# A change to a kernel

A Trainium2 kernel in raw Bass. Each change is traced through the code before it is run; then its result is given, and at the end why.

## The inputs

From the reference program:

~~~python
D_MODEL = 1024
BATCH = 1
SEQ = 512
DEPTH = 2
GRID_W = 64
CTX_LEN = 256
HEAD_DIM = 64
EPS = 1e-6
HG_HEADS = 4
HG_DK = 64
HG_DV = 64
HG_WIDTH = HG_HEADS * HG_DK
HG_CHUNK = 64
SWA_HEADS = 6
SWA_KV_HEADS = 2
SWA_GROUP = SWA_HEADS // SWA_KV_HEADS
SWA_WINDOW = 128
SWA_BLOCK = 128
ROPE_BASE = 10000.0
NAT_HEADS = 6
NAT_ROWS = 8
NAT_COLS = 16
NAT_QCOLS = 16
NAT_SLAB = 32
MIX_WIDTH = HG_WIDTH + SWA_HEADS * HEAD_DIM + NAT_HEADS * HEAD_DIM
PROJ_SPLITS = (HG_WIDTH,) * 5 + (SWA_HEADS * HEAD_DIM, SWA_KV_HEADS * HEAD_DIM, SWA_KV_HEADS * HEAD_DIM) + (NAT_HEADS * HEAD_DIM,) * 3
PROJ_WIDTH = sum(PROJ_SPLITS)
PEER_HEADS = 8
PEER_NKEYS = 128
PEER_EXPERTS = PEER_NKEYS * PEER_NKEYS
PEER_DK = 256
PEER_TOPK = 16
PEER_BLOCK = 128
kernel_name = "hybrid_hgrn2_swa_natten_peer_dit"
_drawn_inputs = setup_inputs
def setup_inputs(seed: int = 0) -> dict:
    key = jax.random.key(seed)
    ks = jax.random.split(key, 19)
    D = D_MODEL
    def n(k, shape, s):
        return jax.random.normal(k, shape, jnp.float32) * s
    return {
        "x": n(ks[0], (BATCH, SEQ, D), 1.0),
        "c": n(ks[1], (BATCH, D), 1.0),
        "ctx": n(ks[2], (BATCH, CTX_LEN, D), 1.0),
        "c_ctx": n(ks[3], (D,), 1.0),
        "w_mod": n(ks[4], (DEPTH, D, 6 * D), 0.5 * D ** -0.5),
        "b_mod": n(ks[5], (DEPTH, 6 * D), 0.01),
        "norm_mix_w": 1.0 + n(ks[6], (DEPTH, D), 0.02),
        "norm_ffn_w": 1.0 + n(ks[7], (DEPTH, D), 0.02),
        "w_in": n(ks[8], (DEPTH, D, PROJ_WIDTH), D ** -0.5),
        "hgrn_lb_logits": n(ks[9], (2, DEPTH, HG_WIDTH), 0.5),
        "hgrn_norm_w": 1.0 + n(ks[10], (DEPTH, HG_WIDTH), 0.02),
        "swa_sink": n(ks[11], (DEPTH, SWA_HEADS), 1.0),
        "nat_rpb": n(ks[12], (DEPTH, NAT_HEADS, 2 * NAT_ROWS - 1, 2 * NAT_COLS - 1), 0.5),
        "w_out": n(ks[13], (DEPTH, MIX_WIDTH, D), MIX_WIDTH ** -0.5),
        "peer_wq": n(ks[14], (DEPTH, D, PEER_HEADS * PEER_DK), D ** -0.5),
        "peer_subkeys": n(ks[15], (DEPTH, PEER_HEADS, 2, PEER_NKEYS, PEER_DK // 2), (PEER_DK // 2) ** -0.5),
        "peer_u": n(ks[16], (DEPTH, PEER_EXPERTS, D), D ** -0.5),
        "peer_v": n(ks[17], (DEPTH, PEER_EXPERTS, D), 0.5),
        "final_norm_w": 1.0 + n(ks[18], (D,), 0.02),
    }
def setup_inputs(seed=0):
    import zlib
    import numpy as np
    out = dict(_drawn_inputs(seed))
    spreads = {}
    factors = {'b_mod': 3.154,
     'norm_mix_w': 6.19,
     'norm_ffn_w': 12.89,
     'hgrn_lb_logits': 6.305,
     'hgrn_norm_w': 7.176,
     'swa_sink': 8.0,
     'nat_rpb': 3.878,
     'final_norm_w': 8.366}
    for name, (base, spread) in spreads.items():
        noise = np.random.default_rng([zlib.crc32(name.encode()), seed]).standard_normal(out[name].shape)
        drawn = base * np.exp(spread * noise) if base else spread * noise
        out[name] = __import__('jax').numpy.asarray(drawn.astype(out[name].dtype))
    for name, factor in factors.items():
        out[name] = (out[name] * factor).astype(out[name].dtype)
    return out
~~~

## The kernel

This version passes the check below. Parts that the changes do not touch are left out, as marked.

~~~python
import numpy as np
import concourse.bass as bass
from concourse import mybir
from contextlib import ExitStack, contextmanager
D = 1024
P = 128
KD = D // P
CTX, SEQ, DEPTH = 256, 512, 2
TOK = CTX + SEQ
NB = TOK // P
CB = CTX // P
GRID_W, GRID_H = 64, SEQ // 64
# ... lines 13 to 32 left out
def first_block(layer):
    return 0 if layer < DEPTH - 1 else CB
# ... lines 35 to 71 left out
    buf, prev, last = [], [], {}
# ... lines 73 to 78 left out
        last[j] = r
# ... lines 80 to 89 left out
        base, outer = self.n, self.term
# ... lines 91 to 95 left out
def build(nc, d, out):
    with ExitStack() as ctx:
# ... lines 98 to 103 left out
        ident = sb("ident", [P, P])
# ... lines 105 to 125 left out
        def view(start, *dims):
            size = int(np.prod(dims))
            assert start + size <= ARENA
            names = "abcde"[:len(dims)]
            spec = " ".join(names)
            flat = arena[:, start:start + size]
            if len(dims) == 1:
                return flat
            return flat.rearrange(f"p ({spec}) -> p {spec}", **dict(zip(names, dims)))
        bT = small[:, 0:64].rearrange("p (n s) -> p n s", s=2)
        nw = small[:, 64:64 + 16].rearrange("p (n k) -> p n k", n=2)
# ... lines 137 to 151 left out
        mix = view(6144, NB, D)
        hgF = view(12288, 6, TOK)
        hvg = view(16896, NB, 512)
        W = 19968
# ... lines 156 to 164 left out
        Sh = view(W2 + 11 * TOK + NB * 64, NB, 64)
        Fd = view(W2 + 12 * TOK, NB)
# ... lines 167 to 170 left out
        rr = view(W + 3072, NB, 4)
        CST = ARENA - 1344
        masks = arena[:, CST:CST + 512].bitcast(U8).rearrange("p (d l t) -> p d l t", d=2, l=LEVELS + 1)
        cosT = view(CST + 512, 4, 32)
        sinT = view(CST + 640, 4, 32)
        swam = view(CST + 768, 2, P)
        natm = view(CST + 1024, GRID_W)
        hnw = view(CST + 1088, 256)
        Q12 = 12288
        q12 = view(Q12, 12 * TOK)
# ... lines 181 to 188 stand in the diff
        biast = [view(4 * TOK + i * 512, 512) for i in range(2)]
        mixT = view(0, KD, TOK)
        FIRST = 8
        LATE = {l: MOD_TILES - FIRST + (FIRST if l + 1 < DEPTH else 0) for l in range(DEPTH)}
        bT1 = view(33804, 16, 2)
        nw1 = view(33836, KD)
        def late_col(j):
            return (j // 3) * D + TW * (1 + j % 3)
        def late_at(l, m):
            each = LATE[l] // 4
            dr = m // each % 2
            return slice(32 * dr, 32 * dr + 2), 6144 + m // (2 * each) * 2 * D + late_col(m % each)
        def late_runs(l, m0):
            res = []
            for m in range(8):
                b = 4 + late_at(l, m0 + m)[0].start // 32
                if res and res[-1][0] == b:
                    res[-1][2] = 2 * m + 2
                else:
                    res.append([b, 2 * m, 2 * m + 2])
            return res
        def late_row(l, m):
            parts, at = late_at(l, m)
            return arena[parts, at:at + TW]
        def bias_row(l, i):
            parts, _ = late_at(l, 8 + i)
            at = 6144 + 4 * D + late_col(i % 4)
            return arena[parts, at:at + TW]
# ... lines 217 to 291 left out
        hx = [nc.dram_tensor(f"hx{i}", (PK * P * PASS, 1), F32).ap() for i in range(2)]
# ... lines 293 to 295 left out
        PS = [ctx.enter_context(nc.psum_tensor(f"PS{i}", [P, 1024], F32)) for i in range(4)]
        bank = [PS[i // 2][:, 512 * (i % 2):512 * (i % 2) + 512] for i in range(8)]
# ... lines 298 to 326 left out
            def end(name):
                stage_end(eng, tally, name)
# ... lines 329 to 336 left out
        def _(sp):
            tally = {"tiles": 0}
            def stream(src, count, width=TILE_F, dense=None):
                base = tally["tiles"]
                def four(i, first):
                    for sl in range(SLOTS):
                        if dense is not None and not isinstance(i, int):
                            sp.wait_ge(s["down_done"], i * SLOTS + (dense * PK + sl - SLOTS + 1))
                        elif not first:
                            sp.wait_ge(s["slot_free"], i * SLOTS + (base + sl - SLOTS + 1))
                        sp.dma_start(ring[:, sl, 0:width],
                                     src[bass.ds(i * SLOTS + sl, 1), :, 0:width].rearrange("o p f -> p (o f)")
                                     ).then_inc(w_ready[sl], 16)
# ... lines 350 to 361 left out
                tally["tiles"] += count
            def tiles(src, first, end):
                for j in range(first, end):
                    n = tally["tiles"]
                    if n >= SLOTS:
                        sp.wait_ge(s["slot_free"], n - SLOTS + 1)
                    sp.dma_start(ring[:, n % SLOTS, :], src[j]).then_inc(w_ready[n % SLOTS], 16)
                    tally["tiles"] += 1
            def products(l, f):
                base, q = tally["tiles"], tally.setdefault("products", 0)
# ... lines 372 to 407 left out
                tally["tiles"] += PK + WQ_TILES
                tally["products"] = q + 1
            for l in range(DEPTH):
# ... lines 411 to 421 left out
                sp.wait_ge(s["hT_act"], NB * (l + 1) + 2 * sum((NB - first_block(m)) // 2 for m in range(l + 1)))
                sp.wait_ge(s["hT_dve"], NB * (l + 1) + 2 * sum((NB - first_block(m)) // 2 for m in range(l + 1)))
# ... lines 424 to 427 left out
        def _(pool):
            t = {}
            end = staged(pool, t)
            def const(dst, src):
                pool.dma_start(dst, src).then_inc(s["consts_in"], 16)
# ... lines 433 to 442 left out
            for l in range(DEPTH):
# ... lines 444 to 446 left out
                for dst, src in ((bT, d["bT"][l]), (nw, d["nw"][l]),
# ... lines 448 to 451 left out
                    pool.dma_start(dst, src).then_inc(s["layer_in"], 16)
                if l + 1 < DEPTH:
                    pool.dma_start(arena[:, 33804:33836], d["bT"][l + 1][:, 0:32]).then_inc(s["next_in"], 16)
                    pool.dma_start(nw1, d["nw"][l + 1][:, 0:KD]).then_inc(s["next_in"], 16)
                for i in range(8):
                    pool.dma_start(bias_row(l, i), d["bgate"][l:l + 1, i * TW:(i + 1) * TW].broadcast_to([2, TW])
                                   ).then_inc(s["bias_row_in"], 16)
# ... lines 459 to 465 left out
                nb = NB - fb
                incl, excl = Bx[:, :, 1:P + 1], Bx[:, :, 0:P]
                with pool.Fori(0, 2) as pr:
                    for dr in range(2):
# ... lines 470 to 472 left out
                        for lv in range(1, LEVELS):
# ... lines 474 to 478 left out
                            before, after_ = lv_halves(excl[:, fb:], lv)
                            ref = after_[:, :, :, 0:1].broadcast_to([P, nb, P // (2 * H), H])
                            pool.tensor_tensor(dl, ref, il if dr == 0 else before, ALU.subtract)
# ... lines 482 to 493 stand in the diff
                    pool.wait_ge(s["bias_used"], wait_value)
                    for r2 in range(2):
                        x0 = NAT_ROWS - 1 - (2 * qb + r2)
# ... lines 497 to 499 left out
                def masked(h, qb):
                    pool.wait_ge(s[f"bias_in{qb % 2}"], h * 64 + (32 * (qb // 2) + 32 + 16 * nbase))
                    bt = biast[qb % 2].rearrange("p (r c) -> p r c", c=GRID_W)
                    pool.tensor_tensor(bt, bt, natm.unsqueeze(1).broadcast_to([P, 8, GRID_W]), ALU.add
# ... lines 504 to 527 left out
                def take_activations(n, b, ks):
                    src, at = hx[(b - f0) // 2], eA[:, b % 2]
# ... lines 530 to 622 left out
                for r, (b, k) in enumerate(order):
# ... lines 624 to 628 left out
                    while homes and r >= due[homes[0][0] + 6]:
                        c, dst, src = homes.pop(0)
                        pool.wait_ge(s["gfull"], dn * PK + c)
                        pool.dma_start(dst, src).then_inc(s["gate_in"], 16)
# ... lines 633 to 650 left out
            for i, b in enumerate((NB - 2, NB - 1, CB, CB + 1)):
                pool.wait_ge(s["fin_ready"], i + 1)
                pool.dma_start(out[(b - CB) * P:(b - CB + 1) * P, :], xo[:, i, :]).then_inc(s[f"fin_out{i % 2}"], 16)
# ... lines 654 to 678 left out
        def items(l, tiles):
            fb, res = first_block(l), []
            for t in tiles:
                if t < 3 or t >= 9:
                    for m in range(2):
                        if fb and query_only(t, m):
                            res.append(("feat", t, (m, fb * P, TOK)))
                        else:
                            res += [("feat", t, (m, at, at + 384)) for at in (0, 384)]
# ... lines 688 to 693 stand in the diff
            at = at_item - own[0]
            return [0] * (at == min(1, late)) + [1] * (at == late)
        def evacuate(op, item, ps):
            kind, tl, part = item
            if kind == "tok":
                b = part
                dst = (hvg[:, b, (tl - 3) * TW:(tl - 2) * TW] if tl < 5 else
                       sqk[:, b, (tl - 5) * TW:(tl - 4) * TW] if tl < 7 else
# ... lines 702 to 708 left out
            for e in range(2):
                if ft < 3:
                    base = (6 + 2 * ft + e) * TOK
                    dst = q12[0:64, base + at:base + end_]
                else:
                    base = (2 + 2 * (ft - 3) + e) * TOK
                    dst = k8[0:64, base + at:base + end_]
# ... lines 716 to 718 left out
        def _(pe):
            t = {"tiles": 0, "items": 0}
            end = staged(pe, t)
            def slot(sl):
# ... lines 723 to 728 stand in the diff
                    n = at_item + t["items"]
                    first_of = at_item == 0 or its[at_item - 1][1] != tl
                    last_of = at_item + 1 == len(its) or its[at_item + 1][1] != tl
                    if n >= 4:
                        pe.wait_ge(s["ev_dve" if n % 2 else "ev_act"], (n - 4) // 2 + 1)
                    g = t["tiles"]
                    if tl == 0:
                        w = slot(g % SLOTS)
                        pe.wait_ge(w_ready[g % SLOTS], 16 * (g // SLOTS + 1))
                        m, at, end_ = part
                        for k in range(KD):
                            mm = pe.matmul(bank[n % 4][:, 0:end_ - at], w[:, k, m * P:(m + 1) * P],
                                           hT[:, k, at:end_], start=(k == 0), stop=(k == KD - 1))
                    else:
                        def product(k, w, h, start=False, stop=False):
                            if kind == "feat":
                                m, at, end_ = part
                                return pe.matmul(bank[n % 4][:, 0:end_ - at], w[:, m * P:(m + 1) * P], h[:, k, at:end_],
                                                 start=start, stop=stop)
                            return pe.matmul(bank[n % 4][:, 0:TW], h[:, k, part * P:(part + 1) * P], w, start=start, stop=stop)
                        if tl == 1 and first_of:
                            t["split"] = t.get("split", 0) + 4
                            pe.wait_ge(s["h_lo"], t["split"])
                        for half in range(2):
                            j = half_at(l, tl) + half
                            if first_of:
                                pe.wait_ge(s["w_lo"], j + 1)
                            for h in (h_high, h_low):
                                for k in range(HALF_K):
                                    mm = product(HALF_K * half + k, w_high[:, j % HALVES, k, :], h,
                                                 start=(half == 0 and h is h_high and k == 0))
                            if last_of:
                                mm.then_inc(s["w_used"], 1)
                        for k in range(KD):
                            mm = product(k, w_low[:, g % SLOTS, k, :], h_high, stop=(k == KD - 1))
                    mm.then_inc(s["proj_done"], 1)
                    if last_of:
# ... lines 766 to 771 stand in the diff
                for i in range(nblk):
                    n = base + i
                    pe.wait_ge(s["xn_ready"], n + 1)
                    if n >= 2:
                        pe.wait_ge(s["hT_act"], n - 1)
                        pe.wait_ge(s["hT_dve"], n - 1)
                    for k in range(KD):
                        mm = pe.transpose(bank[2 * (n % 2) + k // 4][:, (k % 4) * P:(k % 4 + 1) * P],
                                          t["xn"][i % 2][:, k * P:(k + 1) * P], ident[:, :])
                    mm.then_inc(s["xT_done"], 1)
                t["norm"] = base + nblk
            def attention(l, first, staged_before):
                us = flow(l)
                def scores(i):
                    kind, head, j = us[i]
                    if i == 0:
                        pe.wait_ge(s["rope_ready"], 4 * (l + 1))
# ... lines 789 to 826 left out
            for l in range(DEPTH):
# ... lines 828 to 836 left out
                    t["tiles"] += FIRST
# ... lines 838 to 855 left out
                            g = t["tiles"] + m
# ... lines 857 to 908 left out
                t["tiles"] += LATE[l]
                end(f"hg{l}")
                pe.wait_ge(s["late_taken"], 2 + (l + 1) * LATE[0] - l * (LATE[0] - LATE[1]))
                for n in range(LATE[l] * 2 - 16):
                    parts, at = late_at(l, n // 2 if n < 16 else n // 2 + 8)
                    at += n % 2 * P
                    mm = pe.transpose(bank[4 + parts.start // 32][:, 2 * n:2 * n + 2], arena[parts, at:at + P],
                                      ident[parts, parts])
# ... lines 917 to 935 stand in the diff
                end(f"attn{l}")
                mb, base = t.get("mixb", 0), t.get("y", 0)
                def turn(i):
                    if mb + i >= 1:
                        pe.wait_ge(s["mixT_used"], 2 * (mb + i))
                    for k in range(KD):
                        mm = pe.transpose(bank[k // 4][:, (k % 4) * P:(k % 4 + 1) * P],
                                          mix[:, fb + i, k * P:(k + 1) * P], ident[:, :])
# ... lines 944 to 947 left out
                for i, b in enumerate(range(fb, NB)):
# ... lines 949 to 965 left out
                t["tiles"] += 4
# ... lines 967 to 985 left out
                        g = t["tiles"] + j
# ... lines 987 to 1004 left out
                for f in gathered_passes(l):
                    after, meet = norm_after(l, f), queries_at(l, f)
# ... lines 1007 to 1011 left out
                        t["tiles"] += WQ_TILES
# ... lines 1013 to 1051 left out
                    t["tiles"] = base + meet * SLOTS
# ... lines 1053 to 1064 left out
                    t["tiles"] = base + PK + WQ_TILES
# ... lines 1066 to 1095 left out
                        pe.wait_ge(w_ready[sl], i * 16 + 16 * (t["tiles"] // SLOTS + 1))
# ... lines 1097 to 1141 left out
                    t["tiles"] += PK
# ... lines 1143 to 1145 left out
        def _(act):
            t = {"items": 0, "tiles": 0}
# ... lines 1148 to 1173 left out
            def norm(blocks, src, nidx, bufs, dst):
                norm_scales(blocks, src, bufs)
                norm_columns(blocks, nidx, dst)
            def high_of_h():
                act.wait_ge(s["hT_act"], t["norm"])
                act.wait_ge(s["hT_dve"], t["norm"])
                act.activation(hS[:, 0], hP, ACT.Copy).then_inc(s["h_hi"], 1)
            def high_of_tile(l, tl, half):
                g, j = tile_at(t["tiles"], l, tl), half_at(l, tl) + half
                if half == 0:
                    act.wait_ge(w_ready[g % SLOTS], 16 * (g // SLOTS + 1))
                if j >= HALVES:
# ... lines 1186 to 1191 stand in the diff
                    n, tl = at_item + t["items"], it[1]
                    if n % 2 == 0:
# ... lines 1194 to 1199 stand in the diff
                t["items"] += len(its)
            def attention(l, first):
                us = flow(l)
                def exps(i):
                    kind, head, j = us[i]
                    w = width(kind, j)
                    act.wait_ge(s["max_ready"], first + (i + 1))
# ... lines 1207 to 1213 left out
                def evac(i):
# ... lines 1215 to 1218 left out
                    act.activation(PT[i % 2][:, 0:w], PS[2][:, 0:w], ACT.Copy).then_inc(s["pt_ready"], 1)
# ... lines 1220 to 1232 left out
            for l in range(DEPTH):
# ... lines 1234 to 1244 left out
                for i in range(0, KD, 2):
                    act.activation(h_high[:, i:i + 2, :], hT[:, i:i + 2, :], ACT.Copy).then_inc(s["h_hi"], 1)
# ... lines 1247 to 1250 left out
                with link.loop(2, 4 if l else 2) as pr:
                    own = slice(fb * P, TOK)
                    for dr in range(2):
# ... lines 1254 to 1267 left out
                        def take_late(j):
# ... lines 1269 to 1271 left out
                            act.activation(arena[32 * dr:32 * dr + 2, bass.ds(pr * (2 * D) + at, TW)],
                                           bank[6 + m % 2][0:2, 0:TW], ACT.Copy).then_inc(s["late_taken"], 1)
# ... lines 1274 to 1295 left out
                        act.activation(KhT, PS[0][:, 0:TOK], ACT.Copy).then_inc(s["st_kht"], 1)
# ... lines 1297 to 1299 left out
                for half in range(2):
                    high_of_tile(l, 5, half)
                act.wait_ge(s["ro_ms"], l + 1)
                link(act.activation(rr[:, fb:, :], rr[:, fb:, :], ACT.Ln))
                act.activation(rr[:, fb:, :], rr[:, fb:, :], ACT.Exp, scale=-0.5).then_inc(s["ro_r"], 1)
                act.wait_ge(s["ro_garg"], l + 1)
# ... lines 1306 to 1325 stand in the diff
                end(f"attn{l}")
                base = t.get("mixb", 0)
                for i, b in enumerate(range(fb, NB)):
                    act.wait_ge(s["mixT_done"], base + i + 1)
                    act.activation(mixT[:, 0:4, b * P:(b + 1) * P], bank[0].rearrange("p (k t) -> p k t", t=P),
                                   ACT.Copy).then_inc(s["mixT_used"], 1)
# ... lines 1332 to 1335 left out
                t["tiles"] += (FIRST if l == 0 else 0) + LATE[l] + IN_TILES + OUT_TILES
                def take_scores(h):
                    act.wait_ge(s["s_done"], 8 * t.get("pass", 0) + h + 1)
                    act.activation(sc[:, h].rearrange("p a b -> p (a b)"), bank[4 + h % 2], ACT.Copy).then_inc(s["s_used"], 1)
                def queries():
                    ps_ = t.get("pass", 0)
                    for n in range(2 * WQ_TILES):
                        act.wait_ge(s["pq_done"], 16 * ps_ + n + 1)
                        act.activation(qP[:, n % 8, :], bank[n % 4][:, 0:PASS], ACT.Copy).then_inc(s["pq_used"], 1)
# ... lines 1345 to 1357 left out
                for f in gathered_passes(l):
                    after, meet, weights = norm_after(l, f), queries_at(l, f), gates_at(l, f)
# ... lines 1360 to 1362 left out
                        t["tiles"] += WQ_TILES
# ... lines 1364 to 1366 left out
                    def high_gathered(i, c, queried, first=False):
# ... lines 1368 to 1372 left out
                        act.activation(wS[:, 2 * (c % 2) * (per == 1), :], ring[:, c % SLOTS, 0:D], ACT.Copy).then_inc(s["xu_hi"], 1)
# ... lines 1374 to 1429 left out
                    t["tiles"] += PK + WQ_TILES
                    t["products"] = t.get("products", 0) + 1
                    end(f"up{l}{f}")
                for b0 in (NB - 2,):
# ... lines 1434 to 1463 left out
                    t0 = t["tiles"]
                    sb_ = sum(split_rows(m) for m in range(l)) * PK
                    def v_high(i, c, first=False):
# ... lines 1467 to 1470 left out
                        act.activation(wS[:, 2 * (c % 2), :], ring[:, sl, D:2 * D], ACT.Copy).then_inc(s["v_hi"], 1)
                    def step(i, c, first=False, last=False):
# ... lines 1473 to 1481 left out
                        act.activation(gS_[:, 2 * (c % 2), :], gel[2 + c % 2], ACT.Copy).then_inc(s["g_hi"], 1)
# ... lines 1483 to 1493 left out
                    t["tiles"] += PK
# ... lines 1495 to 1504 left out
        def _(dve):
            t = {"items": 0, "tiles": 0}
            end = staged(dve, t)
            link = Chain(dve, s["dve_chain"])
            def norm_variance(blocks):
# ... lines 1510 to 1512 left out
                dve.tensor_scalar(ss[:, 0:n], ss[:, 0:n], 1.0 / D, EPS, ALU.mult, ALU.add).then_inc(s["var_ready"], 1)
            def norm_rows(i, src, bufs):
# ... lines 1515 to 1518 left out
                dve.tensor_scalar(bufs[i % 2], src[:, i, :], rs[:, i:i + 1], None, ALU.mult).then_inc(s["xn_ready"], 1)
# ... lines 1520 to 1528 left out
            def norm(blocks, src, nidx, bufs, dst, begun=False):
                if not begun:
                    norm_variance(blocks)
                    norm_rows(0, src, bufs)
                for i, b in enumerate(blocks):
                    if i + 1 < len(blocks):
                        norm_rows(i + 1, src, bufs)
                    norm_columns(i, b, nidx, dst)
                t["norm"] = t.get("norm", 0) + len(blocks)
            def low_of_h():
# ... lines 1539 to 1541 left out
                dve.tensor_tensor(hS[:, 1], hP, hS[:, 0].bitcast(F32), ALU.subtract).then_inc(s["h_lo"], 1)
            def low_of_tile(l, tl, half):
                g, j = tile_at(t["tiles"], l, tl), half_at(l, tl) + half
                dve.wait_ge(s["w_hi"], j + 1)
                dve.tensor_tensor(w_low[:, g % SLOTS, half * HALF_K:(half + 1) * HALF_K, :].rearrange("p k c -> p (k c)"),
# ... lines 1547 to 1554 stand in the diff
                        dve.wait_ge(s["proj_done"], n + 1)
                        evacuate(dve.tensor_copy, it, bank[n % 4]).then_inc(s["ev_dve"], 1)
# ... lines 1557 to 1562 stand in the diff
                dve.tensor_scalar(qst[0:64, at:], q12[0:64, head * TOK + at:head * TOK + TOK], HD ** -0.5, None, ALU.mult
                                  ).then_inc(s["q_staged"], 1)
            def attention(l, first, nat_n):
                us, turns = flow(l), heads_in_turn()
                def pre(i):
                    (kind, head, j), c = us[i], slice(i % 4, i % 4 + 1)
                    w, S = width(kind, j), PS[i % 2]
                    dve.wait_ge(s["scores_done"], first + (i + 1))
                    if kind == "swa" and j >= 0:
                        edges = ([(0, CTX)] if j >= 1 else []) + ([(1, CTX + (2 if j >= 1 else 1) * P)] if j < 3 else [])
                        for m, col in edges:
                            last = dve.tensor_tensor(S[:, col:col + P], S[:, col:col + P], swam[:, m, :], ALU.add)
# ... lines 1575 to 1759 left out
            dve.tensor_tensor(lbt[:, :, :, 0:1], lbt[:, :, :, 0:1], lbt[:, :, :, 1:2], ALU.add).then_inc(s["set_v"], 1)
# ... lines 1761 to 1766 left out
            for l in range(DEPTH):
                fb = first_block(l)
                nb = NB - fb
                def modulate(n, at, runs, b, w):
                    for src, k0, k1 in runs:
                        last = dve.tensor_tensor(modp[:, n * 16 + k0:n * 16 + k1, :],
                                                 bank[src][:, at + 2 * k0:at + 2 * k1].rearrange("p (n s) -> p n s", s=2),
                                                 b[:, k0:k1, :], ALU.add)
                    link(last)
                    link(dve.tensor_scalar(modA[:, n, :, :], modp[:, n * 16 + 8:n * 16 + 16, :], 1.0, None, ALU.add))
                    link(dve.tensor_tensor(modA[:, n, :, :], modA[:, n, :, :], w.unsqueeze(2).broadcast_to([P, KD, 2]),
                                           ALU.mult))
# ... lines 1779 to 1791 left out
                for i in range(0, KD, 2):
                    t["split"] = t.get("split", 0) + 1
                    dve.wait_ge(s["h_hi"], t["split"])
                    dve.tensor_tensor(h_low[:, i:i + 2, :], hT[:, i:i + 2, :], h_high[:, i:i + 2, :].bitcast(F32),
                                      ALU.subtract).then_inc(s["h_lo"], 1)
# ... lines 1797 to 1808 left out
                with link.loop(2, per) as pr:
                    for dr in range(2):
                        def n_(per_dir, k):
                            return pr * (2 * per_dir) + (4 * l + dr) * per_dir + k
                        def save(way):
                            count = pr * 2 + (4 * l + way + 1)
                            dve.wait_ge(s["st_out"], count)
                            for e in range(2):
                                dst = mix[:, fb:, bass.ds(pr * P + 64 * e, 64)]
                                src = bank[4 + e][:, fb * 64:NB * 64].rearrange("p (c d) -> p c d", d=64)
# ... lines 1819 to 1839 left out
                        dve.tensor_tensor(k_s, lf_s, z_s, ALU.subtract).then_inc(s["hg_karg"], 1)
# ... lines 1841 to 1859 left out
                        def diff_first():
# ... lines 1861 to 1864 left out
                            dve.tensor_tensor(drt, ir if dr == 0 else xr, xr, ALU.subtract).then_inc(s["lv_first"], 1)
# ... lines 1866 to 1880 left out
                        def merge(lv):
# ... lines 1882 to 1885 left out
                            for e in range(2):
                                if lv >= 0:
# ... lines 1888 to 1890 left out
                                    src = PS[lv % 3][:, 0:TOK].rearrange(
                                        "p (c e b h) -> p c e b h", c=NB, e=2, h=1 << lv)[:, fb:, e]
                                else:
                                    dst = Asc[:, e, fb:]
                                    mk = masks[:, dr, LEVELS, :].unsqueeze(1).broadcast_to([P, nb, P])
                                    src = chunks3(PS[1 + e][:, 0:TOK])[:, fb:]
# ... lines 1897 to 1903 left out
                        dve.tensor_tensor(chunks3(Dl[0]), Bx[:, :, P:P + 1].broadcast_to([P, NB, P]),
                                          incl if dr == 0 else excl, ALU.subtract).then_inc(s["st_diff"], 1)
# ... lines 1906 to 1915 left out
                        for n in range(NB - 1):
                            c = order[n]
                            op = dve.scalar_tensor_tensor(out=Sh[:, n + 1, :], in0=Sh[:, n, :], scalar=Fd[:, c:c + 1],
                                                          in1=Ub[:, c, :], op0=ALU.mult, op1=ALU.add)
# ... lines 1920 to 1926 left out
                for half in range(2):
                    low_of_tile(l, 5, half)
                ho = mix[:, fb:, 0:256]
                g4 = gS[:, fb:, :].rearrange("p c (h d) -> p c h d", d=64)
                gin = hvg[:, fb:, 256:512]
                gt = gT[:, fb:, :]
                link(dve.tensor_tensor(gS[:, fb:, :], ho, ho, ALU.mult))
# ... lines 1934 to 1985 stand in the diff
                attention(l, t.get("units", 1), 4 * NAT_H * l + 1)
                t["units"] = t.get("units", 1) + 12 * U
                end(f"attn{l}")
                mb, base = t.get("mixb", 0), t.get("y", 0)
                t["mixb"] = mb + nb
                t["gate"] = t.get("gate", 0) + 2 + nb
# ... lines 1992 to 1997 left out
                for i, b in enumerate(range(fb, NB)):
# ... lines 1999 to 2060 left out
                for f in gathered_passes(l):
# ... lines 2062 to 2068 left out
                    def low_gathered(c):
# ... lines 2070 to 2073 left out
                        dve.tensor_tensor(wS[:, at + 1, :], ring[:, c % SLOTS, 0:D], wS[:, at, :].bitcast(F32),
                                          ALU.subtract).then_inc(s["slot_free"], 1)
# ... lines 2076 to 2092 left out
                        t["tiles"] += WQ_TILES
# ... lines 2094 to 2115 left out
                    steps = retrieve(t["pass"], 32 * (q + 1), 4 * gates_at(l, f) + 1)
# ... lines 2117 to 2136 left out
                    t["tiles"] += PK + WQ_TILES
                    end(f"up{l}{f}")
                for b0 in (NB - 2,):
# ... lines 2140 to 2168 left out
                    def v_low(c):
                        dve.wait_ge(s["v_hi"], sb_ + c + 1)
                        dve.tensor_tensor(wS[:, 2 * (c % 2) + 1, :], ring[:, c % SLOTS, D:2 * D],
                                          wS[:, 2 * (c % 2), :].bitcast(F32), ALU.subtract).then_inc(s["slot_free"], 1)
# ... lines 2173 to 2183 left out
                    def step(c):
# ... lines 2185 to 2192 left out
                        if split_rows(l):
                            dve.wait_ge(s["g_hi"], sb_ + c + 1)
                            dve.tensor_tensor(gS_[:, 2 * (c % 2) + 1, :], gel[2 + c % 2],
                                              gS_[:, 2 * (c % 2), :].bitcast(F32), ALU.subtract).then_inc(s["gated"], 1)
# ... lines 2197 to 2206 left out
                    def settle(b):
# ... lines 2208 to 2210 left out
                        dve.tensor_tensor(xrX[:, b - fb, :], xrX[:, b - fb, :], y, ALU.add).then_inc(s["xr_ready"], 1)
# ... lines 2212 to 2217 left out
                    t["tiles"] += PK
# ... lines 2219 to 2221 left out
                    for tb in range(2):
                        link(dve.tensor_tensor(yP, PS[2 + tb][:, :], gbP, ALU.mult))
                        t["xr"] = t.get("xr", 0) + 1
                        dve.tensor_tensor(xr[:, tb, :], xr[:, tb, :], yP, ALU.add).then_inc(s["xr_ready"], 1)
# ... lines 2226 to 2233 left out
            dve.tensor_scalar(ss[:, 0:4], ss[:, 0:4], 1.0 / D, EPS, ALU.mult, ALU.add).then_inc(s["var_ready"], 1)
# ... lines 2235 to 2238 left out
def shape_tables():
    ident = np.eye(P, dtype=np.float32)
# ... lines 2241 to 2254 left out
    rope = np.stack([np.cos(ang), np.sin(ang)]).astype(np.float32).reshape(2, 4, P, 32).transpose(2, 0, 1, 3)
# ... lines 2256 to 2265 left out
def lay_out(a):
# ... lines 2267 to 2270 left out
    wcat, wq, ex, bT, nw, rpb, subk, bgate = [], [], [], [], [], [], [], []
# ... lines 2272 to 2313 left out
~~~

## The check

Each version is built for the chip and then run in the instruction-level simulator with its race detector on. The run must end, and the outputs must be finite and agree with the reference within bounds. A version can fail by a data race, a semaphore race, a deadlock, NaN or inf, wrong values, a read of memory that it has not written, or a refusal by the build. The simulator fills memory that was never written with NaN and refuses most reads of bytes that still belong to an earlier tile.

## Change 1, to the kernel above

~~~diff
--- before.py
+++ after.py
@@ -181,8 +181,8 @@
         k8 = view(21504, 8 * TOK)
         v8 = view(27648, NB, 512)
         sqk = view(30720, NB, 512)
-        rq = view(0, 512)
-        rt = view(512, 512)
+        rqs = [view(26112 + 512 * i, 512) for i in range(2)]
+        rt = view(27136, 512)
         qst = view(30720, TOK)
         Pm = [view(i * TOK, TOK) for i in range(2)]
         PT = [view((2 + i) * TOK, TOK) for i in range(2)]
@@ -482,12 +482,12 @@
                             pool.tensor_tensor(drt, ir if dr == 0 else after_, ref, ALU.subtract).then_inc(s["lv_diff"], 1)
                 end(f"hg{l}")
                 pool.wait_ge(s["mod_done"], l + 1)
-                pool.memset(k8[64:128, :], 0.0)
                 for i in range(8):
                     pool.dma_start(d["gates"][l][:, i * TW:(i + 1) * TW], late_row(l, 8 + i)).then_inc(s["gates_out"], 16)
+                pool.wait_ge(s["rope_T"], NB * (l + 1))
+                pool.memset(k8[64:128, :], 0.0)
                 pool.wait_ge(s["gates_out"], 128 * (l + 1))
                 end(f"projB{l}")
-                end(f"rope{l}")
                 U = 4 + (CB if first_block(l) == 0 else 0)
                 nbase = t.get("nat", 0)
                 def bias(h, qb, wait_value):
@@ -688,6 +688,9 @@
                 else:
                     res += [("tok", t, b) for b in range(fb if query_only(t, 0) else 0, NB)]
             return res
+        def turned_behind(l, at_item):
+            b, odd = divmod(at_item - (18 if l < DEPTH - 1 else 14), 2)
+            return b if not odd and 0 <= b < NB else None
         def halves_behind(its, at_item):
             own = [i for i, it in enumerate(its) if it[1] == its[at_item][1]]
             late = len(own) - 2
@@ -723,6 +726,18 @@
                 return ring[:, sl, :].rearrange("p (k c) -> p k c", k=KD)
             def tile_in(sl, i=0):
                 pe.wait_ge(w_ready[sl], i * 16 + 16 * (t["tiles"] // SLOTS + 1))
+            def turn_keys(l, b):
+                n = NB * l + b
+                if b >= CB:
+                    pe.wait_ge(s["rope_ready"], 4 * l + b - CB + 1)
+                else:
+                    pe.wait_ge(s["mod_done"], l + 1)
+                if n >= 2:
+                    pe.wait_ge(s["rope_used"], n - 1)
+                src = sqk[:, b, :] if b < CB else rqs[b % 2]
+                for m in range(0 if b >= first_block(l) else 3, 4):
+                    mm = pe.transpose(bank[6 + b % 2][:, m * P:(m + 1) * P], src[:, m * P:(m + 1) * P], ident[:, :])
+                mm.then_inc(s["rope_T"], 1)
             def project(l, tiles):
                 its = items(l, tiles)
                 for at_item, (kind, tl, part) in enumerate(its):
@@ -766,6 +781,9 @@
                         pe.wait_ge(s["proj_done"], n + 1)
                         pe.nop().then_inc(s["slot_free"], 1)
                         t["tiles"] += 1
+                    b = turned_behind(l, at_item) if tiles[0] == 5 else None
+                    if b is not None:
+                        turn_keys(l, b)
                 t["items"] += len(its)
             def norm(nblk):
                 base = t.get("norm", 0)
@@ -917,19 +935,6 @@
                 mm.then_inc(s["lateT_done"], 1)
                 project(l, range(5, 12))
                 end(f"projB{l}")
-                base = t.get("rope", 0)
-                for b in range(NB):
-                    n = base + b
-                    if b >= CB:
-                        pe.wait_ge(s["rope_ready"], 4 * l + b - CB + 1)
-                    if n >= 1:
-                        pe.wait_ge(s["rope_used"], n)
-                    src = sqk[:, b, :] if b < CB else rq
-                    for m in range(0 if b >= fb else 3, 4):
-                        mm = pe.transpose(bank[0][:, m * P:(m + 1) * P], src[:, m * P:(m + 1) * P], ident[:, :])
-                    mm.then_inc(s["rope_T"], 1)
-                t["rope"] = base + NB
-                end(f"rope{l}")
                 U = len(units(l))
                 attention(l, t.get("units", 1), t.get("heads", 0))
                 t["units"], t["heads"] = t.get("units", 1) + 12 * U, t.get("heads", 0) + 12
@@ -1186,6 +1191,17 @@
                     act.wait_ge(s["w_used"], j - HALVES + 1)
                 act.activation(w_high[:, j % HALVES].rearrange("p k c -> p (k c)"),
                                ring[:, g % SLOTS, half * D:(half + 1) * D], ACT.Copy).then_inc(s["w_hi"], 1)
+            def turned_keys(l, b):
+                q12v = q12.rearrange("p (h t) -> p h t", t=TOK)
+                k8v = k8.rearrange("p (h t) -> p h t", t=TOK)
+                ps4 = bank[6 + b % 2].rearrange("p (m t) -> p m t", t=P)
+                act.wait_ge(s["rope_T"], NB * l + b + 1)
+                ts = slice(b * P, (b + 1) * P)
+                for e in range(2):
+                    if b >= first_block(l):
+                        act.activation(q12v[0:64, e:6:2, ts], ps4[64 * e:64 * e + 64, 0:3, :], ACT.Copy)
+                    last = act.activation(k8v[0:64, e, ts], ps4[64 * e:64 * e + 64, 3, :], ACT.Copy)
+                last.then_inc(s["rope_used"], 1)
             def project(l, tiles):
                 its = items(l, tiles)
                 for at_item, it in enumerate(its):
@@ -1194,6 +1210,9 @@
                         act.wait_ge(s["proj_done"], n + 1)
                         evacuate(lambda dd, ss_: act.activation(dd, ss_, ACT.Copy), it, bank[n % 4]
                                  ).then_inc(s["ev_act"], 1)
+                    b = turned_behind(l, at_item) if tiles[0] == 5 else None
+                    if b is not None:
+                        turned_keys(l, b)
                     for half in halves_behind(its, at_item):
                         if 0 < tl < tiles[-1]:
                             high_of_tile(l, tl + 1, half)
@@ -1306,20 +1325,6 @@
                 act.activation(gT[:, fb:, :], gT[:, fb:, :], ACT.Exp).then_inc(s["ro_g"], 1)
                 project(l, range(5, 12))
                 end(f"projB{l}")
-                base = t.get("rope", 0)
-                q12v = q12.rearrange("p (h t) -> p h t", t=TOK)
-                k8v = k8.rearrange("p (h t) -> p h t", t=TOK)
-                ps4 = bank[0].rearrange("p (m t) -> p m t", t=P)
-                for b in range(NB):
-                    act.wait_ge(s["rope_T"], base + b + 1)
-                    ts = slice(b * P, (b + 1) * P)
-                    for e in range(2):
-                        if b >= fb:
-                            act.activation(q12v[0:64, e:6:2, ts], ps4[64 * e:64 * e + 64, 0:3, :], ACT.Copy)
-                        last = act.activation(k8v[0:64, e, ts], ps4[64 * e:64 * e + 64, 3, :], ACT.Copy)
-                    last.then_inc(s["rope_used"], 1)
-                t["rope"] = base + NB
-                end(f"rope{l}")
                 U = len(units(l))
                 attention(l, t.get("units", 1))
                 t["units"] = t.get("units", 1) + 12 * U
@@ -1547,8 +1552,8 @@
                                   ring[:, g % SLOTS, half * D:(half + 1) * D],
                                   w_high[:, j % HALVES].rearrange("p k c -> p (k c)").bitcast(F32),
                                   ALU.subtract).then_inc(s["w_lo"], 1)
-            def project(l, tiles):
-                its = items(l, tiles)
+            def project(l, tiles, beside=()):
+                steps, its = iter(beside), items(l, tiles)
                 for at_item, it in enumerate(its):
                     n, tl = at_item + t["items"], it[1]
                     if n % 2:
@@ -1557,6 +1562,7 @@
                     for half in halves_behind(its, at_item):
                         if 0 < tl < tiles[-1]:
                             low_of_tile(l, tl + 1, half)
+                    next(steps, None)
                 t["items"] += len(its)
             def stage_queries(l, head):
                 at = first_block(l) * P
@@ -1934,52 +1940,71 @@
                 link(dve.tensor_reduce(rr[:, fb:, :], g4, AX, ALU.add))
                 dve.tensor_scalar(rr[:, fb:, :], rr[:, fb:, :], 1.0 / 64, EPS, ALU.mult, ALU.add).then_inc(s["ro_ms"], 1)
                 dve.tensor_scalar(gt, gin, -1.0, 80.0, ALU.mult, ALU.min).then_inc(s["ro_garg"], 1)
-                dve.wait_ge(s["ro_g"], l + 1)
-                link(dve.tensor_scalar(gt, gt, 1.0, None, ALU.add))
-                link(dve.reciprocal(gt, gt))
-                link(dve.tensor_tensor(gt, gt, gin, ALU.mult))
-                link(dve.tensor_tensor(gt, gt, hnw.unsqueeze(1).broadcast_to([P, nb, 256]), ALU.mult))
-                dve.wait_ge(s["ro_r"], l + 1)
-                for c in range(fb, NB):
-                    h4 = mix[:, c, 0:256].rearrange("p (h d) -> p h d", d=64)
-                    last = dve.tensor_tensor(h4, h4, rr[:, c, :].unsqueeze(2).broadcast_to([P, 4, 64]), ALU.mult)
-                link(last)
-                link(dve.tensor_tensor(ho, ho, gt, ALU.mult))
-                dve.wait_ge(s["lateT_done"], l + 1)
-                modulate(1, 0, late_runs(l, 0), bT[:, 16:32, :], nw[:, 1, :])
-                if l + 1 < DEPTH:
-                    dve.wait_ge(s["next_in"], 32)
-                    modulate(0, 32, late_runs(l, 16), bT1, nw1)
-                dve.wait_ge(s["bias_row_in"], 128 * (l + 1))
-                for i in range(8):
-                    last = dve.tensor_tensor(late_row(l, 8 + i), late_row(l, 8 + i), bias_row(l, i), ALU.add)
-                last.then_inc(s["mod_done"], 1)
-                project(l, range(5, 12))
+                def readout(l, fb, nb, ho, gt, gin, modulate):
+                    dve.wait_ge(s["ro_g"], l + 1)
+                    link(dve.tensor_scalar(gt, gt, 1.0, None, ALU.add))
+                    yield 0
+                    link(dve.reciprocal(gt, gt))
+                    yield 0
+                    link(dve.tensor_tensor(gt, gt, gin, ALU.mult))
+                    yield 0
+                    link(dve.tensor_tensor(gt, gt, hnw.unsqueeze(1).broadcast_to([P, nb, 256]), ALU.mult))
+                    yield 0
+                    dve.wait_ge(s["ro_r"], l + 1)
+                    for c in range(fb, NB):
+                        h4 = mix[:, c, 0:256].rearrange("p (h d) -> p h d", d=64)
+                        last = dve.tensor_tensor(h4, h4, rr[:, c, :].unsqueeze(2).broadcast_to([P, 4, 64]), ALU.mult)
+                    link(last)
+                    yield 0
+                    link(dve.tensor_tensor(ho, ho, gt, ALU.mult))
+                    yield 0
+                    dve.wait_ge(s["lateT_done"], l + 1)
+                    modulate(1, 0, late_runs(l, 0), bT[:, 16:32, :], nw[:, 1, :])
+                    yield 0
+                    if l + 1 < DEPTH:
+                        dve.wait_ge(s["next_in"], 32)
+                        modulate(0, 32, late_runs(l, 16), bT1, nw1)
+                        yield 0
+                    dve.wait_ge(s["bias_row_in"], 128 * (l + 1))
+                    for i in range(8):
+                        last = dve.tensor_tensor(late_row(l, 8 + i), late_row(l, 8 + i), bias_row(l, i), ALU.add)
+                    last.then_inc(s["mod_done"], 1)
+                    yield 0
+                    yield from rotated(l)
+                def rotated(l):
+                    sixes = [i for i, it in enumerate(items(l, range(5, 12))) if it[1] == 6]
+                    last_six = t["items"] + sixes[-1]
+                    dve.wait_ge(s["ev_act"], last_six // 2 + 1)
+                    dve.wait_ge(s["ev_dve"], (last_six + 1) // 2)
+                    for j in range(4):
+                        b = CB + j
+                        rq = rqs[b % 2]
+                        def four(ap):
+                            return ap.rearrange("p (g o i) -> p g o i", o=2, i=16)
+                        def half(ap):
+                            return ap.rearrange("p (h f i) -> p h f i", f=2, i=16)
+                        xi = four(sqk[:, b, :])
+                        x1, x2 = (xi[:, :, o, :].rearrange("p (h f) i -> p h f i", f=2) for o in range(2))
+                        yo = four(rq)
+                        y1, y2 = (yo[:, :, o, :].rearrange("p (h f) i -> p h f i", f=2) for o in range(2))
+                        cs, sn = (tt[:, j, :].rearrange("p (f i) -> p f i", f=2).unsqueeze(1).broadcast_to([P, 8, 2, 16])
+                                  for tt in (cosT, sinT))
+                        t1, t2 = half(rt[:, 0:256]), half(rt[:, 256:512])
+                        dve.tensor_tensor(t1, x1, cs, ALU.mult)
+                        link(dve.tensor_tensor(t2, x2, sn, ALU.mult))
+                        yield 0
+                        if j >= 2:
+                            dve.wait_ge(s["rope_T"], NB * l + b - 1)
+                        link(dve.tensor_tensor(y1, t1, t2, ALU.subtract))
+                        dve.tensor_tensor(t1, x2, cs, ALU.mult)
+                        link(dve.tensor_tensor(t2, x1, sn, ALU.mult))
+                        yield 0
+                        dve.tensor_tensor(y2, t1, t2, ALU.add).then_inc(s["rope_ready"], 1)
+                        dve.wait_ge(s["rope_ready"], 4 * l + j + 1)
+                        yield 0
+                project(l, range(5, 12), readout(l, fb, nb, ho, gt, gin, modulate))
                 t["tiles"] += (FIRST if l == 0 else 0) + LATE[l] + IN_TILES + OUT_TILES
                 end(f"projB{l}")
-                for j in range(4):
-                    b = CB + j
-                    def four(ap):
-                        return ap.rearrange("p (g o i) -> p g o i", o=2, i=16)
-                    def half(ap):
-                        return ap.rearrange("p (h f i) -> p h f i", f=2, i=16)
-                    xi = four(sqk[:, b, :])
-                    x1, x2 = (xi[:, :, o, :].rearrange("p (h f) i -> p h f i", f=2) for o in range(2))
-                    yo = four(rq)
-                    y1, y2 = (yo[:, :, o, :].rearrange("p (h f) i -> p h f i", f=2) for o in range(2))
-                    cs, sn = (tt[:, j, :].rearrange("p (f i) -> p f i", f=2).unsqueeze(1).broadcast_to([P, 8, 2, 16])
-                              for tt in (cosT, sinT))
-                    t1, t2 = half(rt[:, 0:256]), half(rt[:, 256:512])
-                    dve.tensor_tensor(t1, x1, cs, ALU.mult)
-                    link(dve.tensor_tensor(t2, x2, sn, ALU.mult))
-                    if j:
-                        dve.wait_ge(s["rope_T"], NB * l + b)
-                    link(dve.tensor_tensor(y1, t1, t2, ALU.subtract))
-                    dve.tensor_tensor(t1, x2, cs, ALU.mult)
-                    link(dve.tensor_tensor(t2, x1, sn, ALU.mult))
-                    dve.tensor_tensor(y2, t1, t2, ALU.add).then_inc(s["rope_ready"], 1)
-                    dve.wait_ge(s["rope_ready"], 4 * l + j + 1)
-                end(f"rope{l}")
                 U = len(units(l))
                 dve.memset(qst[64:128, :], 0.0)
                 stage_queries(l, 0)
~~~

### Trace

1. The diff, hunk by hunk.
 - Views: `rq`, `rt` (arena 0 to 1024) become `rqs` (26112, 26624) and `rt` (27136), inside `k8` (21504 to 27648).
 - Pool: the memset of `k8[64:128]` moves behind `wait_ge(rope_T, NB*(l+1))`; `end("rope")` goes.
 - `turned_behind(l, at_item)` is new: block b sits behind item 18+2b, or 14+2b in the last layer.
 - PE: `turn_keys` writes banks 6 and 7, with waits on `rope_ready`, `mod_done`, `rope_used`; `project` calls it; the old loop on bank 0 goes.
 - ACT: `turned_keys` reads banks 6 and 7 into `q12` and `k8`; `project` calls it; the old loop goes.
 - DVE: `project` takes `beside` and runs one `next(steps, None)` per item.
 - DVE: the readout, both `modulate` calls, the bias adds and the rotation become the generators `readout` and `rotated`, run inside `project`.

2. New homes of `rqs` and `rt`. 26112 − 21504 = 4608 = 6·768, so they cover heads 6 and 7 of `k8`: 26112 to 27648. `evacuate` writes `base = (2 + 2*(ft-3) + e)*TOK`, so heads 6 and 7 belong to ft 5, which is tile 11, m = 1: items 34 and 35 in layer 0. Could those evacuations hit a rotation still in use? Block 5 is turned behind item 28. ACT passes `wait_ge(rope_T, NB*l + 6)` there, before its item 34. DVE's item 35 waits for `proj_done` of a matmul that PE issues after block 5's transposes, and the Trainium skill's TensorE page states that matmuls start and complete in program order, a transpose being a matmul in transpose mode. DVE's own reads of `rt` end with its wait on `rope_ready`. The suspicion closes.

3. Pool's memset. Rows 64 to 127 of heads 6 and 7 hold `rqs`, which uses all 128 partitions. `rope_T >= 6*(l+1)` means every transpose of the layer has completed its read. The last `rt` read is ordered through `rope_ready`, which PE waits for before block 5's transpose. Both are ahead of the memset.

4. PSUM banks. `project` uses `bank[n % 4]`, 0 to 3. `late_runs` names banks 4 + 0 or 1, so `modulate` reads 4 and 5. `turn_keys` uses 6 and 7, and for n >= 2 waits `rope_used >= n-1`, which is the evacuation of block n−2 in the same bank. ACT's earlier reads of `bank[6 + m % 2]` are the late rows; PE waits for `late_taken` before the transposes ahead of `project`. No collision appears.

5. `turn_keys` for b < CB waits `mod_done >= l+1`, not a count on `ev_dve`. Are blocks 0 and 1 of `sqk` evacuated by then? In layer 0, tiles 5 and 6 are items 0 to 11, and PE at item 18 has already waited for evacuations up to item 14 (n−4). That orders them.

6. The generator against the item counter, in layer 0. `first_block(0)` is 0 and NB = 768/128 = 6. `items` gives six "tok" items to tile 5 (0 to 5) and six to tile 6 (6 to 11). DVE's `project` evacuates only `if n % 2`, then handles the halves, then runs `next(steps, None)`, which stands at loop level and so runs once per item, even or odd.
 The chunks of `readout`, by call:
 - 0: `gt + 1.0`
 - 1: reciprocal
 - 2: times `gin`
 - 3: times `hnw`
 - 4: the `rr` loop
 - 5: `ho * gt`
 - 6: `lateT_done` and `modulate(1, ...)`
 - 7: `next_in` and `modulate(0, ...)`, since l + 1 < DEPTH
 - 8: bias adds and `mod_done`
 - 9: `yield from rotated(l)`, whose first lines are waits.
 So `rotated` starts behind item 9.

7. What does that start wait for? `sixes[-1]` is 11, `last_six = t["items"] + 11`, then `dve.wait_ge(s["ev_act"], last_six // 2 + 1)` and `dve.wait_ge(s["ev_dve"], (last_six + 1) // 2)`. `t["items"]` is added to only after the loop, so it is still the base. With tiles 0 to 4 projected first, the base is 3·4 + 2·6 = 24 in layer 0. `last_six` = 35, so the waits are `ev_act >= 18` and `ev_dve >= 18`.

8. Who raises `ev_dve`? The printed producer is `evacuate(dve.tensor_copy, it, bank[n % 4]).then_inc(s["ev_dve"], 1)` in DVE's own `project`, once per odd n. PE's wait `(n - 4) // 2 + 1` fixes the count: odd n = 5 needs 1, that of n = 1. So the count is the number of odd n evacuated so far. Behind at_item 9, n = 33, the odd values 1 to 33 make 17. The eighteenth is n = 35, at_item 11, which DVE issues two loop turns after this wait.

9. Does anything let the wait pass? The wait sits on the Vector queue, which the skill calls strict FIFO, and the evacuation of n = 35 stands behind it on that queue. Is the result tied to an even base? With base 25, `last_six` = 36, (36+1)//2 = 18, and behind at_item 9 (n = 34) only 17 odd values have been evacuated; n = 35 is still later. The same shortfall results. The `ev_act` wait is harmless: ACT's items 8 and 10 need only PE, and PE at at_item 10 waits on ACT's item 6.

10. Consequence by engine. DVE blocks at `ev_dve >= 18` holding 17. PE proceeds to at_item 15 (n = 39), which needs `ev_dve >= 18` as well, if weight halves let it get that far; `low_of_tile` also stays unissued. ACT then starves on `proj_done`. Pool has `mod_done`, but stops at `rope_T >= 6`, which no transpose reaches since PE's first turn is behind item 18. SP waits on slots. Nothing can move.

11. Layer 1 for comparison: without chunk 7, `rotated` starts behind item 8. Tile 5 has 4 items if it is query-only, tile 6 then ends at item 9, again ahead of the evacuations done. The offset 14 in `turned_behind` fits that count. The schedule is one or two items early there too.

12. Could a race appear before the hang? During items 0 to 9, DVE's evacuations go to `sqk` while the readout uses `gT`, `mix`, `rr` and `hvg`. The first of the ACT half of those evacuations (items 0, 2 and 4) could go beside the readout before the change too, since ACT enters `project` after `ro_g`; whether an unprinted view overlaps `sqk` cannot be told. Nothing printed shows an unordered pair.

13. Weighing. The new homes in `k8` and banks 6 and 7 are ordered. The wait of step 7 is certain to be unmet on every schedule, because the only instruction that can satisfy it lies behind it on the same queue. The expected outcome is a deadlock in layer 0's second projection.

Verdict before the run: it deadlocks (chance of passing: 3 in 100).

### Result

The version deadlocked.

~~~text
DeadlockException: Deadlock detected!
simulate(): machine quiescent with 44 timeline(s) still parked — deadlock:
  core 0 I-1191: parked on SemWait { wait: SyncWait { sync_type: semaphore, id: 156, ant_name: Some("rope_T"), wait_mode: sem_ge_imm, wait_value: Some(6), wait_reg: None }, receive_overhead_ns: 35 }
  core 0 I-142: parked on SemWait { wait: SyncWait { sync_type: semaphore, id: 107, ant_name: Some("slot_free"), wait_mode: sem_ge_imm, wait_value: Some(40), wait_reg: None }, receive_overhead_ns: 0 }
  core 0 I-17522: parked on SemWait { wait: SyncWait { sync_type: semaphore, id: 124, ant_name: Some("proj_done"), wait_mode: sem_ge_imm, wait_value: Some(37), wait_reg: None }, receive_overhead_ns: 8 }
  core 0 I-21442: parked on SemWait { wait: SyncWait { sync_type: semaphore, id: 126, ant_name: Some("ev_dve"), wait_mode: sem_ge_imm, wait_value: Some(18), wait_reg: None }, receive_overhead_ns: 7 }
  core 0 I-8606: parked on SemWait { wait: SyncWait { sync_type: semaphore, id: 206, ant_name: Some("w_lo"), wait_mode: sem_ge_imm, wait_value: Some(14), wait_reg: None }, receive_overhead_ns: 29 }
[cut]
~~~

## Trying a fix

Steps 7 and 8 found it: the Vector queue parks on `ev_dve` 18, held by item 11. `w_lo` 14 is tile 7's second half, behind item 10. Rotation must start behind item 12, so its `rope_T` 4 wait follows tile 9's halves (item 22); otherwise that wait deadlocks too.

~~~diff
--- before.py
+++ after.py
@@ -1971,4 +1971,6 @@
                     last.then_inc(s["mod_done"], 1)
                     yield 0
+                    for _ in range(3):
+                        yield 0
                     yield from rotated(l)
                 def rotated(l):
~~~

Three empty steps start `rotated` behind item 12 in layer 0 and likely 11 in layer 1, past tile 6. The `rope_T` waits then fall behind items 19 and 22, likely 18 and 21; the weight halves PE needs are already issued. Rotated blocks are ready before their turns. The risk is what the hang hid: left-out views overlapping `rqs` or early `q12` writes, and whether `end` covers what `end("rope")` did. The schedule closes on paper, so passing is favoured. Chance of passing: 77 in 100.

The patched version passed the check.

The run confirms that the patched version ends with right values; it was not run on a chip. It cures the fault. No run tested the second wait alone. "Rotation must start behind item 12" is too strong: behind item 11 the `ev_dve` wait is already met, so two of the added steps must stand ahead of that wait, and the third could stand inside `rotated`, behind that wait and ahead of the wait for `rope_T` 4. The layer 1 numbers 11, 18 and 21 follow from the count of steps, but that they lie past tile 6 and behind the weight halves that PE needs rests on `query_only`, which is left out. The patch starts the rotation three items later, and in layer 0 its last step, behind item 23, is still inside `project`. Its literal 3 must be checked again after any change in the steps or tiles.

## Why change 1 failed

The deciding rule is that a wait cannot be met by an instruction behind it on its own queue. It comes from the code's order and the skill pages, which call VectorE's queue strict FIFO. Before the change the rotation stood after the whole `project`, so every evacuation of DVE was already ahead of it. A chip would hang too (not run).

The trace in hindsight. The verdict was right. Steps 6 to 9 decided it, and their numbers recount.

One statement did not come to pass. Step 10: "PE proceeds to at_item 15 (n = 39)", though hedged by the weight halves; PE stops at item 12 (n = 36), since DVE had issued only tile 7's first half, behind item 7.

Step 11's "one or two items early there too" rests on layer 1's item base, whose `query_only` is left out: if that base is even it is one item early, if odd not early at all. Step 2's link from ft 5 to tile 11 also rests on left-out lines. The first run stopped in layer 0, and the patched version starts `rotated` later, so neither run settles step 11. The pass bears out the buffers of steps 2 to 4 for the patched order only.

To carry over. When work is interleaved into a loop on one queue and waits on a semaphore that the same loop raises, count the increments issued ahead of the wait on that queue, those of its own iteration that precede it included, add what other queues can still raise, and compare the sum with the wait value. For increments from another queue, check that whatever that queue needs from this one first is also issued ahead of the wait, as with `rope_T` 4 and tile 9's halves.
